# A change to a kernel

A Trainium2 kernel in Tile. Each change is traced through the code before it is run; then its result is given, and at the end why.

## The reference

~~~python
import numpy as np
def setup_inputs():
    return {
        "x": np.random.randn(8192, 8192).astype(np.float32),
    }
def reference(x: np.ndarray) -> np.ndarray:
    a, b = np.split(x, 2, axis=-1)
    return a * (1 / (1 + np.exp(-b)))
import numpy as _np_drawn
_drawn = setup_inputs
def setup_inputs():
    _np_drawn.random.seed(32211537)
    return _drawn()
~~~

## The kernel

This version passes the check below.

~~~python
from contextlib import ExitStack
import concourse.bass as bass
import concourse.tile as tile
from concourse import mybir
from concourse._compat import with_exitstack
P = 128
R = 2
SLOTS = 2
QUARTERS = [slice(k * 1024, (k + 1) * 1024) for k in range(4)]
HALVES = [slice(0, 2048), slice(2048, 4096)]
class _Program:
    def __init__(self, nc, x, out):
        self.nc = nc
        fp32 = mybir.dt.float32
        n_rows, n_cols = x.shape
        self.half = n_cols // 2
        self.n_tiles = n_rows // (P * R) + 1
        bounds = [0, *range(P, n_rows, P * R), n_rows]
        self.r = [(b - a) // P for a, b in zip(bounds, bounds[1:])]
        per = lambda t: [t[a:b].rearrange("(p r) m -> p (r m)", p=P) for a, b in zip(bounds, bounds[1:])]
        self.x, self.out = per(x), per(out)
        self.xs = [nc.alloc_sbuf_tensor(f"x_sb{s}", [P, R * n_cols], fp32).ap() for s in range(SLOTS)]
        self.os = [nc.alloc_sbuf_tensor(f"o_sb{s}", [P, R * self.half], fp32).ap() for s in range(SLOTS)]
        self.loaded = [nc.alloc_semaphore(f"loaded{s}") for s in range(SLOTS)]
        self.ready = [nc.alloc_semaphore(f"ready{s}") for s in range(SLOTS)]
        self.product = nc.alloc_semaphore("product")
        self.sigmoid = nc.alloc_semaphore("sigmoid")
        self.arrived = nc.alloc_semaphore("arrived")
        self.last = nc.alloc_semaphore("last")
        self.to_ready, self.stored = [0] * SLOTS, [0] * SLOTS
        self.products = self.sigmoids = self.lasts = 0
        self.done = {}
    def load(self, i):
        s = i % SLOTS
        ins = self.nc.sync.dma_start(out=self.xs[s][:, : self.r[i] * 2 * self.half], in_=self.x[i])
        ins.then_inc(self.loaded[s], 16)
        if i >= SLOTS:
            ins._wait_ge(self.product, self.done[i - SLOTS])
        return ins
    def work(self, i, pieces):
        nc, s = self.nc, i % SLOTS
        rows = self.xs[s].rearrange("p (r h m) -> p r h m", r=R, h=2)
        packed = self.os[s].rearrange("p (r m) -> p r m", r=R)
        waits = []
        for k, (r, c) in enumerate(pieces):
            b = rows[:, r, 1, c]
            sig = nc.scalar.activation(out=b, in_=b, func=mybir.ActivationFunctionType.Sigmoid)
            if k == 0:
                sig._wait_ge(self.loaded[s], 16 * (i // SLOTS + 1))
                self.to_ready[s] += 1 + self.stored[s]
                waits.append((self.ready[s], self.to_ready[s]))
                sig.then_inc(self.ready[s], 1)
                self.stored[s] = 0
            else:
                self.sigmoids += 1
                waits.append((self.sigmoid, self.sigmoids))
                sig.then_inc(self.sigmoid, 1)
        for (r, c), wait in zip(pieces, waits):
            mul = nc.vector.tensor_mul(out=packed[:, r, c], in0=rows[:, r, 0, c], in1=rows[:, r, 1, c])
            mul._wait_ge(*wait)
            mul.then_inc(self.product, 1)
            self.products += 1
        self.done[i] = self.products
    def store(self, i, lo=0, hi=None, products=None):
        s, final = i % SLOTS, i == self.n_tiles - 1
        hi = self.r[i] * self.half if hi is None else hi
        queue = self.nc.sync if final else self.nc.scalar
        ins = queue.dma_start(out=self.out[i][:, lo:hi], in_=self.os[s][:, lo:hi])
        ins._wait_ge(self.product, self.done[i] if products is None else products)
        if final:
            self.lasts += 16
            ins.then_inc(self.last, 16)
        else:
            self.stored[s] += 16
            ins.then_inc(self.ready[s], 16)
        return ins
    def trace(self):
        n, half = self.n_tiles, self.half
        one = slice(0, 1)
        whole = [(slice(0, R), slice(0, half))]
        fourths = [(slice(r, r + 1), c) for r in range(R) for c in HALVES]
        works = {0: [(one, c) for c in (QUARTERS[0], QUARTERS[1], HALVES[1])], 1: fourths,
                 n - 2: fourths, n - 1: [(one, c) for c in HALVES]}
        self.load(1)
        for i in range(n):
            self.work(i, works.get(i, whole))
            if i + SLOTS < n:
                self.load(i + SLOTS)
            if i < n - 1:
                self.store(i)
        for k, c in enumerate(HALVES):
            self.store(n - 1, c.start, c.stop, self.products - 1 + k)
    def close(self):
        nc, s = self.nc, (self.n_tiles - 2) % SLOTS
        for engine in (nc.scalar, nc.vector, nc.sync):
            engine.drain().then_inc(self.arrived, 1)
        nc.gpsimd.wait_ge(self.arrived, 3)
        nc.gpsimd.wait_ge(self.ready[s], self.to_ready[s] + self.stored[s])
        ids = sorted(h.num for h in (*self.loaded, *self.ready, self.product, self.sigmoid, self.arrived))
        assert ids == list(range(ids[0], ids[-1] + 1)) and self.last.num not in ids
        nc.gpsimd.sem_clear(range(ids[0], ids[-1] + 1))
        nc.gpsimd.drain()
        nc.sync.wait_ge(self.last, self.lasts).then_inc(self.last, -self.lasts)
def _launch_early(nc):
    SP = mybir.EngineType.SP
    entry, body = (b.instructions for b in nc.main_func.blocks[:2])
    load = next(i for i in body if i.engine == SP and i.opcode == "DMACopy")
    assert not load.sync_info.on_wait
    body.remove(load)
    where = next(k for k, i in enumerate(entry) if i.engine == SP and i.opcode == "Drain")
    entry.insert(where, load)
@with_exitstack
def kernel_body(
    ctx: ExitStack,
    tc: tile.TileContext,
    x: bass.AP,
    out: bass.AP,
):
    nc = tc.nc
    prog = _Program(nc, x, out)
    tc.info.no_tile_sem_insts.add(prog.load(0).ins.name)
    tc.close()
    tc.compile()
    _launch_early(nc)
    prog.trace()
    prog.close()
_INS = ['x']
_OUTS = [((8192, 4096), 'float32')]
def kernel(**inputs):
    import numpy as _np
    import concourse.bacc as _bacc
    import concourse.tile as _tile
    from concourse import mybir as _mybir
    from concourse.bass_utils import run_bass_kernel_spmd as _run
    nc = _bacc.Bacc("TRN2", target_bir_lowering=False, num_devices=1)
    arrays, args = {}, []
    for name in _INS:
        a = _np.ascontiguousarray(inputs[name])
        if a.dtype.kind in "iu":
            a = a.astype(_np.int64)
        arrays[f"in_{name}_dram"] = a
        args.append(nc.dram_tensor(f"in_{name}_dram", a.shape, _mybir.dt.from_np(a.dtype), kind="ExternalInput").ap())
    for i, (shape, dtype) in enumerate(_OUTS):
        dt = _mybir.dt.from_np(_np.dtype(dtype))
        args.append(nc.dram_tensor(f"out_{i}_dram", shape, dt, kind="ExternalOutput").ap())
    with _tile.TileContext(nc) as tc:
        kernel_body(tc, *args)
    r = _run(nc, [arrays], core_ids=[0])
    got = tuple(r.results[0][f"out_{i}_dram"] for i in range(len(_OUTS)))
    return got[0]
~~~

## The check

Each version is built for the chip and then run in the instruction-level simulator with its race detector on. The run must end, and the outputs must be finite and agree with the reference within bounds. A version can fail by a data race, a semaphore race, a deadlock, NaN or inf, wrong values, a read of memory that it has not written, or a refusal by the build. The simulator fills memory that was never written with NaN and refuses most reads of bytes that still belong to an earlier tile. Tile gives a tile its slot at its first write; tiles of one tag take their slots in the order in which the code first writes them, while other ready work may be reordered; a deadlock over slots is found when the kernel is built.

## Change 1, to the kernel above

~~~diff
--- before.py
+++ after.py
@@ -25,6 +25,7 @@
         self.ready = [nc.alloc_semaphore(f"ready{s}") for s in range(SLOTS)]
         self.product = nc.alloc_semaphore("product")
         self.sigmoid = nc.alloc_semaphore("sigmoid")
+        self.odd = nc.alloc_semaphore("odd")
         self.arrived = nc.alloc_semaphore("arrived")
         self.last = nc.alloc_semaphore("last")
         self.to_ready, self.stored = [0] * SLOTS, [0] * SLOTS
@@ -37,7 +38,17 @@
         if i >= SLOTS:
             ins._wait_ge(self.product, self.done[i - SLOTS])
         return ins
-    def work(self, i, pieces):
+    def load_first(self, k):
+        area = self.xs[0][k::2, k * 2 * self.half : (k + 1) * 2 * self.half]
+        ins = self.nc.sync.dma_start(out=area, in_=self.x[0][k::2])
+        return ins.then_inc(self.odd if k else self.loaded[0], 16)
+    def store_first(self, k, lo, hi, products):
+        area = self.os[0][k::2, k * self.half + lo : k * self.half + hi]
+        ins = self.nc.scalar.dma_start(out=self.out[0][k::2, lo:hi], in_=area)
+        ins._wait_ge(self.product, products)
+        self.stored[0] += 16
+        return ins.then_inc(self.ready[0], 16)
+    def work(self, i, pieces, behind=()):
         nc, s = self.nc, i % SLOTS
         rows = self.xs[s].rearrange("p (r h m) -> p r h m", r=R, h=2)
         packed = self.os[s].rearrange("p (r m) -> p r m", r=R)
@@ -52,9 +63,14 @@
                 sig.then_inc(self.ready[s], 1)
                 self.stored[s] = 0
             else:
+                if i == 0 and r.start == 1 and c.start == 0:
+                    sig._wait_ge(self.odd, 16)
                 self.sigmoids += 1
                 waits.append((self.sigmoid, self.sigmoids))
                 sig.then_inc(self.sigmoid, 1)
+            for after, store in behind:
+                if after == k:
+                    self.store_first(*store)
         for (r, c), wait in zip(pieces, waits):
             mul = nc.vector.tensor_mul(out=packed[:, r, c], in0=rows[:, r, 0, c], in1=rows[:, r, 1, c])
             mul._wait_ge(*wait)
@@ -76,13 +92,16 @@
         return ins
     def trace(self):
         n, half = self.n_tiles, self.half
-        one = slice(0, 1)
+        one, two = slice(0, 1), slice(1, 2)
         whole = [(slice(0, R), slice(0, half))]
         fourths = [(slice(r, r + 1), c) for r in range(R) for c in HALVES]
-        works = {0: [(one, c) for c in (QUARTERS[0], QUARTERS[1], HALVES[1])], 1: fourths,
-                 n - 2: fourths, n - 1: [(one, c) for c in HALVES]}
+        first = [(one, QUARTERS[0]), (one, QUARTERS[1]), (one, HALVES[1]), (two, HALVES[0]), (two, HALVES[1])]
+        works = {1: fourths, n - 2: fourths, n - 1: [(one, c) for c in HALVES]}
+        self.load_first(1)
         self.load(1)
-        for i in range(n):
+        self.work(0, first, [(2, (0, 0, half // 2, 2)), (3, (0, half // 2, half, 3)), (4, (1, 0, half, 5))])
+        self.load(2)
+        for i in range(1, n):
             self.work(i, works.get(i, whole))
             if i + SLOTS < n:
                 self.load(i + SLOTS)
@@ -96,7 +115,7 @@
             engine.drain().then_inc(self.arrived, 1)
         nc.gpsimd.wait_ge(self.arrived, 3)
         nc.gpsimd.wait_ge(self.ready[s], self.to_ready[s] + self.stored[s])
-        ids = sorted(h.num for h in (*self.loaded, *self.ready, self.product, self.sigmoid, self.arrived))
+        ids = sorted(h.num for h in (*self.loaded, *self.ready, self.product, self.sigmoid, self.odd, self.arrived))
         assert ids == list(range(ids[0], ids[-1] + 1)) and self.last.num not in ids
         nc.gpsimd.sem_clear(range(ids[0], ids[-1] + 1))
         nc.gpsimd.drain()
@@ -118,7 +137,7 @@
 ):
     nc = tc.nc
     prog = _Program(nc, x, out)
-    tc.info.no_tile_sem_insts.add(prog.load(0).ins.name)
+    tc.info.no_tile_sem_insts.add(prog.load_first(0).ins.name)
     tc.close()
     tc.compile()
     _launch_early(nc)
~~~

### Trace

**Step 1. The diff, hunk by hunk.**
- Hunk 1 allocates semaphore `odd` between `sigmoid` and `arrived`.
- Hunk 2 adds `load_first(k)`, which writes `xs[0][k::2, k*8192:(k+1)*8192]` from `x[0][k::2]`, incrementing `loaded[0]` for k = 0 and `odd` for k = 1. It adds `store_first`, which reads `os[0][k::2, ...]`, waits on `product` and increments `ready[0]`. `work` gains `behind`.
- Hunk 3 puts a wait on `odd` at the fourth piece of tile 0 and emits stores between sigmoids.
- Hunk 4 gives tile 0 five pieces instead of three, with three stores.
- Hunk 5 adds `odd` to the cleared range; hunk 6 makes the early load `load_first(0)`.

**Step 2. Shapes of tile 0.** n_rows = 8192, P*R = 256, n_tiles = 33. `bounds` = [0, 128, 384, ..., 8064, 8192]: range(128, 8192, 256) has 32 entries, the last 128 + 31*256 = 8064. So r[0] = 1, r[1..31] = 2, r[32] = 1. `x[0]` is [128, 8192]; row p of the DRAM tile belongs to partition p. `out[0]` is [128, 4096].

`x[0][k::2]` is [64, 8192], rows of parity k. `xs[0]` is [128, 16384]; `area` is partitions k, k+2, ..., columns 0..8191 for k = 0 and 8192..16383 for k = 1. Shapes match. Even rows lie in the r = 0 half of even partitions, odd rows in the r = 1 half of odd partitions.

**Step 3. Who writes the rest?** The pieces of tile 0 are `rows[:, r, 1, c]`, all 128 partitions. Piece (one, QUARTERS[0]) reads `xs[0][0:128, 4096:5120]`. Even partitions come from `load_first(0)`. Odd partitions of columns 0..8191 in slot 0: who writes them before this activation? `load_first(0)` steps `0::2`, so it skips them. `load_first(1)` writes odd partitions only at columns 8192..16383. `load(1)` writes `xs[1]`. `load(2)` writes `xs[0]` whole, but waits on `product >= done[0]` = 5, after every tile 0 multiply. No memset exists. So the odd partitions of row half 0 are unwritten at the first sigmoid.

Could the slice mean something else? `k::2` on dim 0 of an `ap()` is a partition step of two; nothing in `load_first` reshapes it. The DMA writes 64 partitions for 64 source rows. The activation reads `rows[:, r, 1, c]` with `:`, all 128. Nothing narrows it: neither `work` nor `pieces` carries a partition selection.

Thus sigmoid piece 0 reads 64 partitions of bytes nothing has written. The simulator fills such memory with NaN. The same holds for in0 of the multiply and for even partitions of the r = 1 pieces.

**Step 4. Would the garbage reach an output?** `store_first(0, ...)` takes `os[0][0::2, ...]`, even partitions, columns lo..hi of r = 0: real products. `store_first(1, 0, 4096, 5)` takes odd partitions at columns 4096..8191, r = 1: real products. Partitions are independent lanes in ScalarE and VectorE, so out would be right. The scheme computes on garbage lanes and discards them. The fault is therefore a read of uninitialised bytes, not an output value.

Which report comes first? The read of NaN-filled memory by an activation is met at the first compute instruction. The check lists a read of memory it has not written as a failure, and NaN on the way as another. The bytes here were never written, which is the root.

**Step 5. Is the partition step legal for the DMA?** The Trainium skill's SBUF page says a compute engine's dim 0 must step exactly one row; that sentence names compute engines, and its DMA counterpart requires only that partitions come from dim 0. Here dim 0 steps two rows, count 64, later dim steps inside the row. The compute operands use `:` with step one. No refusal follows from the printed lines. Descriptor counts are small: k = 16 divides 64.

**Step 6. Semaphore trip, tile 0.** Sigmoid 0 waits `loaded[0] >= 16`, raised by `load_first(0)`. `to_ready[0]` = 1, `ready[0]` = 1. Sigmoids 1..4 raise `sigmoid` to 4, and `waits` lists (ready[0],1), (sigmoid,1)..(sigmoid,4). The fourth piece, r.start = 1, c.start = 0, waits `odd >= 16`; the fifth follows on the same engine queue, behind that wait. `load_first(1)` is the only incrementer of `odd`.

Stores: after k = 2, a store waits product 2; after k = 3, product 3; after k = 4, product 5. Multiply 0 needs sigmoid 0, multiply 1 needs sigmoid 1; both precede the first store on the ACT queue, so no cycle. Product 3 needs sigmoid 2, issued earlier. Product 5 needs sigmoid 4, issued before. No deadlock.

**Step 7. `ready[0]` across the stores.** Three stores add 48, `stored[0]` = 48. A concern: can the first multiply's wait of `ready[0] >= 1` be met by a store increment instead of sigmoid 0? The stores wait on product >= 2, which needs multiply 0 to have completed, so no. Tile 2: `to_ready[0]` = 1 + 1 + 48 = 50, met only with all three stores and sigmoid 2 complete. In `work` the store happens after `stored[s] = 0` at k = 0, so the 48 survives. Consistent.

**Step 8. Tile 2 slot reuse.** `load(2)` waits product 5 = done[0], covering every tile 0 read and, through the multiplies, the sigmoids. It also overwrites the area of both first loads, whose completion reached `loaded[0]` and `odd` before the sigmoids. `loaded[0]` for tile 2 is 16*(1+1) = 32: one 16 from `load_first(0)`, one from `load(2)`. Consistent.

**Step 9. Early launch and close.** `_launch_early` moves the first SP DMACopy without waits, `load_first(0)`, as before. `ids` now contain loaded x2, ready x2, product, sigmoid, odd, arrived, allocated consecutively, with `last` after. The assert holds. `odd` is final before SP, ACT and DVE drain, since sigmoid 3 waited for it.

**Step 10. Weighing.** Synchronisation closes throughout. What remains is certain on every schedule: the activation over all 128 partitions of `xs[0]` when only the even ones were loaded, which reads never-written bytes at the first sigmoid. The simulator is expected to stop there; whether it labels the NaN read as uninitialised memory or as NaN on the way is the smaller uncertainty, and the never-written read is the direct description.

Verdict before the run: it reads memory that it has not written, or goes out of bounds (chance of passing: 5 in 100).

### Result

The version read memory that it had not written, or went out of bounds.

~~~text
RuntimeError: Attempt to read data for sbuf tensor x_sb0 (id: 6) accessed memory that's partially uninitialized
~~~

## Trying a fix

Step 3 found it: x_sb0, called partially uninitialized, holds only even partitions of its first row half, yet the operands span all 128. In this fix loads, compute and stores name the same lanes; compute cannot step by two, so halves 0:64 and 64:128 replace the parities.

~~~diff
--- before.py
+++ after.py
@@ -40,10 +40,12 @@
         return ins
     def load_first(self, k):
-        area = self.xs[0][k::2, k * 2 * self.half : (k + 1) * 2 * self.half]
-        ins = self.nc.sync.dma_start(out=area, in_=self.x[0][k::2])
+        lanes = slice(k * P // 2, (k + 1) * P // 2)
+        area = self.xs[0][lanes, k * 2 * self.half : (k + 1) * 2 * self.half]
+        ins = self.nc.sync.dma_start(out=area, in_=self.x[0][lanes])
         return ins.then_inc(self.odd if k else self.loaded[0], 16)
     def store_first(self, k, lo, hi, products):
-        area = self.os[0][k::2, k * self.half + lo : k * self.half + hi]
-        ins = self.nc.scalar.dma_start(out=self.out[0][k::2, lo:hi], in_=area)
+        lanes = slice(k * P // 2, (k + 1) * P // 2)
+        area = self.os[0][lanes, k * self.half + lo : k * self.half + hi]
+        ins = self.nc.scalar.dma_start(out=self.out[0][lanes, lo:hi], in_=area)
         ins._wait_ge(self.product, products)
         self.stored[0] += 16
@@ -53,7 +55,8 @@
         rows = self.xs[s].rearrange("p (r h m) -> p r h m", r=R, h=2)
         packed = self.os[s].rearrange("p (r m) -> p r m", r=R)
+        lanes = lambda r: slice(r.start * P // 2, r.stop * P // 2) if i == 0 else slice(0, P)
         waits = []
         for k, (r, c) in enumerate(pieces):
-            b = rows[:, r, 1, c]
+            b = rows[lanes(r), r, 1, c]
             sig = nc.scalar.activation(out=b, in_=b, func=mybir.ActivationFunctionType.Sigmoid)
             if k == 0:
@@ -73,5 +76,6 @@
                     self.store_first(*store)
         for (r, c), wait in zip(pieces, waits):
-            mul = nc.vector.tensor_mul(out=packed[:, r, c], in0=rows[:, r, 0, c], in1=rows[:, r, 1, c])
+            p = lanes(r)
+            mul = nc.vector.tensor_mul(out=packed[p, r, c], in0=rows[p, r, 0, c], in1=rows[p, r, 1, c])
             mul._wait_ge(*wait)
             mul.then_inc(self.product, 1)
~~~

Tile 0's first three pieces read partitions 0 to 63, filled before `loaded[0]` reaches 16; the last two read 64 to 127, filled before `odd` reaches 16. The stores take the same lanes and rows. Both multiply inputs start at one partition, 0 or 64. Semaphore counts stay as they were: five products and 48 from the stores. A fault hidden behind the early stop is the remaining risk, and a small one. Chance of passing: 91 in 100.

The patched version passed the check.

The pass confirms the lane split: every tile 0 operand now reads only loaded partitions, so the patch cures the fault. The two first loads, five pieces and three early stores stay. What it gives up is the parity layout: each of these first loads and early stores takes one contiguous half of the partitions. No hunk was tested alone, and the patched version was not run on a chip.

## Why change 1 failed

The check sets the rule: an activation or a multiply like these may not read bytes never written, even in lanes whose results are dropped. Before the change `load(0)` wrote all 128 partitions of the columns that the `one` pieces read.

On a chip (not run) the code points to a checker-only objection: the stores take even partitions of the first row half and odd ones of the second, all loaded, and the Trainium skill's VectorE page calls each partition lane an independent pipeline.

The trace in hindsight. The forecast before the first run was right. Step 3 decided it, by asking who writes the odd partitions of columns 0 to 8191 before the first sigmoid and finding nobody. Recounted: 33 tiles; 64 partitions per first load; `ready[0]` reaches 1, then 49, and tile 2 waits for 50; `loaded[0]` for tile 2 is 32.

Step 9's consecutive semaphore numbers rested on an allocator not printed; a simulated run means that assert passed. The message settles step 10's doubt between unwritten memory and NaN. The patched version keeps the waits and counts of steps 6 to 8, and its pass bears them out with the new lanes. Step 5's stepped DMA got past the build, but the patched version no longer uses it and no run settles it on a chip. Step 4's right output with garbage lanes was not run to the end.

To carry over. When a load is split or narrowed, compare the partitions and columns that each later read takes with those written before it, even if the surplus lanes are never stored.
